# A change to a kernel

A Trainium2 kernel in raw Bass. Each change is traced through the code before it is run; then its result is given, and at the end why.

## The inputs

From the reference program:

~~~python
D_MODEL = 1024
BATCH = 1
SEQ = 1024
DEPTH = 1
CHUNK = 64
N_MIXERS = 2
N_FOX = (DEPTH + N_MIXERS - 1) // N_MIXERS
N_S5 = DEPTH // N_MIXERS
FOX_HEADS = 16
FOX_HEAD_DIM = 64
FOX_WIDTH = FOX_HEADS * FOX_HEAD_DIM
Q_BLOCK = 128
FORGET_BIAS_INIT = 2.0
S5_WIDTH = D_MODEL
S5_GROUP = 16
S5_GROUPS = S5_WIDTH // S5_GROUP
S5_STATE = 64
DT_MIN = 1e-3
DT_MAX = 1e-1
PLE_DIM = 256
RMS_EPS = 1e-6
NEG_INF = -1e30
kernel_name = "fox_s5_interleaved_sandwich_ple"
~~~

The reference program's inputs, by name, type and shape:

~~~text
x: float32 [1, 1024, 1024]
p: float32 [1, 1, 1024, 256]
ln_pre: float32 [1, 1024]
ln_post: float32 [1, 1024]
fox_w_in: float32 [1, 1024, 4112]
fox_b_f: float32 [1, 16]
fox_w_out: float32 [1, 1024, 1024]
s5_w_in: float32 [0, 1024, 2048]
s5_lambda_re: float32 [0, 64, 64]
s5_lambda_im: float32 [0, 64, 64]
s5_log_dt: float32 [0, 64]
s5_b_re: float32 [0, 64, 64, 16]
s5_b_im: float32 [0, 64, 64, 16]
s5_c_re: float32 [0, 64, 16, 64]
s5_c_im: float32 [0, 64, 16, 64]
s5_d: float32 [0, 1024]
s5_w_glu: float32 [0, 1024, 1024]
s5_b_glu: float32 [0, 1024]
s5_w_out: float32 [0, 1024, 1024]
ple_w_proj: float32 [1, 256, 1024]
ple_w_gate: float32 [1, 1024, 1024]
ple_b_gate: float32 [1, 1024]
~~~

## The kernel

This version passes the check below. Parts that the changes do not touch are left out, as marked.

~~~python
from contextlib import ExitStack
import numpy as np
import concourse.bass as bass
from concourse import mybir
from concourse.alu_op_type import AluOpType as ALU
F32 = mybir.dt.float32
F32R = mybir.dt.float32r
BF16 = mybir.dt.bfloat16
ACT = mybir.ActivationFunctionType
P = 128
D = 1024
T = 1024
KT = D // P
TT = T // P
HEADS = 16
HD = 64
PAIRS = HEADS // 2
QUADS = HEADS // 4
VC = 4 * HD + 4
PLE = 256
PK = PLE // P
EPS = 1e-6
NEG = -1e30
BIG = 3e38
HALF = 512
GW = 256
GROUPS = T // GW
UNITS = 2 * GROUPS
SCALE = HD ** -0.5
MMS = 3
W_HALF = (0, 1, 0)
M_HALF = (0, 0, 1)
BLOCK = KT * MMS
QK_BLOCKS = 4
U_Z = 2 * PAIRS
U_Y = U_Z + KT
U_G = U_Y + KT
U_END = U_G + KT
CHUNKS = [(g, r, c) for g in range(GROUPS) for r in range(2) for c in range(g + 1)]
NCH = len(CHUNKS)
LAG = CHUNKS.index((GROUPS - 1, 0, 0))
def chunks_until(g, r):
    return CHUNKS.index((g, r, g)) + 1
FILL = (6, 8, 10, 12, 12, 12, 12, 24)
FILL_TO = [sum(FILL[:j + 1]) for j in range(TT)]
def step_order(first=False, last=False):
    def chunks_of(j):
        g = GROUPS - 1 if j < 2 else (j - 2) // 2
        back = int(j < 2)
        return [] if first and back else [(back, n) for n, (a, r, _) in enumerate(CHUNKS) if (a, r) == (g, j % 2)]
    order, filled = [], 0
    def fill(until):
        nonlocal filled
        while filled < until and not last:
            m1 = min(until, (filled // BLOCK + 1) * BLOCK)
            order.append(("fill", filled, m1))
            filled = m1
            if filled % BLOCK == 0:
                order.append(("block", filled // BLOCK - 1))
    if first:
        fill(BLOCK)
    for j in range(TT):
        mine = chunks_of(j)
        following = chunks_of(j + 1) if j % 2 == 0 else []
        order.append(("logits", j))
        start, parts = filled, len(mine) + 1
        share = lambda q: start + max(0, FILL_TO[j] - start) * q // parts
        order.append(("take", j, 0))
        if j % 2 == 0 and mine:
            fill(share(1))
            order.append(("turn", *mine[0]))
        order += [("take", j, 1), ("exp", j, 0)]
        if j % 2:
            order.append(("scale", j - 1))
        for q, chunk in enumerate(mine):
            for ahead in (mine + following)[q + 1:q + 2]:
                order.append(("turn", *ahead))
            if q == 0:
                order.append(("exp", j, 1))
            fill(share(q + 2))
            order.append(("weigh", *chunk))
        if not mine:
            order.append(("exp", j, 1))
        fill(FILL_TO[j])
        if j % 2:
            order.append(("scale", j))
    return order
TAIL = [("turn", 0, LAG)] + [x for n in range(LAG, NCH) for x in
        ([("turn", 0, n + 1)] if n + 1 < NCH else []) +
        [("fill", (n - LAG) * 2 * BLOCK // (NCH - LAG), (n + 1 - LAG) * 2 * BLOCK // (NCH - LAG)), ("weigh", 0, n)]]
def key_width(j):
    w = (j + 1) * P
    return w, (1 if w <= HALF else 2)
PLACES = 4
PLACE_W = [(TT - PLACES + 1 + s) * P for s in range(PLACES)]
PLACE_AT = [sum(PLACE_W[:s]) for s in range(PLACES)]
HEAD_W = sum(PLACE_W)
def build(nc, x_nat, x_t, wv, w_all, w_ple, p_t, f_bias, g_pre, g_post, b_gate, scratch, out_t):
    with ExitStack() as ctx:
        def sb(name, shape, dt):
            return ctx.enter_context(nc.sbuf_tensor(name, shape, dt))
        def sem(name):
            return ctx.enter_context(nc.semaphore(name))
        xh = sb("xh", [P, KT, T], F32R)
        xl = sb("xl", [P, KT, T], F32R)
        qk = sb("qk", [P, 2, 4, T], F32R)
        vs = sb("vs", [P, TT, 2, P], F32R)
        pt = sb("pt", [P, 2, 2, 2, GW], F32R)
        wraw = sb("wraw", [P, KT * P], F32)
        wsp = sb("wsp", [P, 2, 2, KT * P], F32R)
        vo = sb("vo", [P, PAIRS, T], F32)
        lp = sb("lp", [P, 2 * HEAD_W], F32)
        cb = sb("cb", [P, 2, T], F32)
        rstd_b = sb("rstd_b", [P, T], F32)
# ... lines 115 to 125 left out
        rinv = sb("rinv", [P, 2 * TT], F32)
        oc = sb("oc", [P, 2, GW], F32)
        ps = ctx.enter_context(nc.psum_tensor("ps", [P, 8, HALF], F32))
        SB, TB, OB, PB = 0, 4, 6, 7
        g_pre_sb, g_post_sb, b_gate_sb = (vecs[:, i, :] for i in range(3))
        wv_raw = [lp[:, i * KT * VC:(i + 1) * KT * VC].rearrange("p (k n) -> p k n", k=KT) for i in range(2)]
        x_nat_sb = [lp[:, 2 * KT * VC:2 * KT * VC + D], cb[:, 0, :]]
        square_out = cb[:, 1, :]
        wv_sp = qk[:].rearrange("p a b t -> p (a b t)")[:, 0:KT * 2 * VC].rearrange("p (k h n) -> p k h n", k=KT, h=2)
        diag = lp[:, 2 * HEAD_W - TT * P:].rearrange("p (t n) -> p t n", t=TT)
        gate_work = [lp[0:HEADS, i * T:(i + 1) * T] for i in range(4)]
        work = [lp[:, i * T:(i + 1) * T] for i in range(2)]
        x_res = [lp[:, (2 + i) * T:(3 + i) * T] for i in range(2)]
# ... lines 139 to 142 left out
        def f32(ap):
            return ap.bitcast(F32)
        def banks(bank, n=2):
            return ps[:, bank:bank + n, :].rearrange("p b n -> p (b n)")
        def lp_at(r, j):
            at = r * HEAD_W + PLACE_AT[j % PLACES]
            return lp[:, at:at + (j + 1) * P]
# ... lines 150 to 155 left out
        p_in = [sem(f"p_in{i}") for i in range(PK)]
        (vecs_in, w_in, cb_in, gates_out) = map(sem, ("vecs_in", "w_in", "cb_in", "gates_out"))
        (zeros_set, const_set, x_hi, x_lo, wv_hi, wv_lo, wv_used, v_ready, v_used_act, v_used_dve) = map(sem, (
            "zeros_set", "const_set", "x_hi", "x_lo", "wv_hi", "wv_lo", "wv_used", "v_ready", "v_used_act", "v_used_dve"))
        (squares, col_act, col_dve, diag_set, rstd_spread, rstd_set, fl_turned, gate_act, gate_dve) = map(sem, (
            "squares", "col_act", "col_dve", "diag_set", "rstd_spread", "rstd_set", "fl_turned", "gate_act", "gate_dve"))
        (w_hi, w_lo, block_ready, block_scaled, block_hi, block_lo) = map(sem, (
            "w_hi", "w_lo", "block_ready", "block_scaled", "block_hi", "block_lo"))
        (logits_ready, logits_set, probs_set, sums_inverted, probs_scaled) = map(sem, (
            "logits_ready", "logits_set", "probs_set", "sums_inverted", "probs_scaled"))
        (turned, pt_hi, pt_lo, pv_done, o_copied, o_added, vs_hi, vs_lo) = map(sem, (
            "turned", "pt_hi", "pt_lo", "pv_done", "o_copied", "o_added", "vs_hi", "vs_lo"))
        (chunk_ready, z_scaled, z_sig, z_mul, oz_set, oz_hi, oz_lo, p_hi, p_lo) = map(sem, (
            "chunk_ready", "z_scaled", "z_sig", "z_mul", "oz_set", "oz_hi", "oz_lo", "p_hi", "p_lo"))
        (y_set, sq_set, sq_added, sum_ready, x1_scaled, x1_set, x1_hi, x1_lo) = map(sem, (
            "y_set", "sq_set", "sq_added", "sum_ready", "x1_scaled", "x1_set", "x1_hi", "x1_lo"))
        (ple_hi, ple_lo, ple_ready, g_sig, g_mul, g_add, sq_clear) = map(sem, (
            "ple_hi", "ple_lo", "ple_ready", "g_sig", "g_mul", "g_add", "sq_clear"))
        act_passed, dve_passed, pool_passed = map(sem, ("act_passed", "dve_passed", "pool_passed"))
        block = ctx.enter_context(nc.Block())
        def later(c):
            return not (isinstance(c, int) and c < 2)
        def wait_apart(eng, passed):
            eng.sem_inc(passed, 1)
        @block.sync
        def _(sp):
            def load_w(u, first=False):
                if not first:
                    sp.wait_ge(w_lo, u)
                sp.dma_start(wraw[:], w_all[bass.ds(u, 1), :, :].rearrange("o p n -> p (o n)")).then_inc(w_in, 16)
            def load_gates(pr):
                for r in range(2):
                    sp.dma_start(cb[:, r, :], scratch[bass.ds(pr * 2 + r, 1), :].to_broadcast([P, T])).then_inc(cb_in, 16)
            for i, v in enumerate((g_pre, g_post, b_gate)):
                sp.dma_start(vecs[:, i, :], v).then_inc(vecs_in, 16)
# ... lines 191 to 197 left out
            for t in range(TT):
                if t >= 2:
                    sp.wait_ge(squares, t - 1)
                sp.dma_start(x_nat_sb[t % 2], x_nat[t, :, :]).then_inc(x_nat_in[t % 2], 16)
            for c in range(2, QUADS):
                sp.wait_ge(wv_lo, (c - 1) * KT // 2)
                sp.dma_start(wv_raw[c % 2], wv[c, :, :, :]).then_inc(wv_in[c % 2], 16)
            load_w(1)
            sp.wait_ge(gate_dve, 6)
            sp.dma_start(scratch, gate_work[0]).then_inc(gates_out, 16)
            sp.wait_ge(gates_out, 16)
            load_gates(0)
            load_w(2)
            load_w(3)
            with sp.Fori(0, PAIRS - 1) as pr:
                load_w(pr * 2 + 4)
                load_w(pr * 2 + 5)
                sp.wait_ge(logits_set, (pr + 1) * 2 * TT)
                load_gates(pr + 1)
            sp.wait_ge(logits_set, PAIRS * 2 * TT)
            for k in range(PK):
                sp.dma_start(cb[:, k, :], p_t[k, :, :]).then_inc(p_in[k], 16)
            with sp.Fori(U_Z + 2, U_G + 2) as u:
                load_w(u)
            sp.wait_ge(sq_added, KT)
            def load_ple(c, par):
                if later(c):
                    sp.wait_ge(ple_lo, c - 1)
                sp.dma_start(ple_raw[par], w_ple[bass.ds(c, 1), :, :].rearrange("o p n -> p (o n)")).then_inc(ple_in[par], 16)
# ... lines 227 to 232 left out
            def store(c, par):
                sp.wait_ge(g_add, c + 1)
                sp.dma_start(out_t[bass.ds(c, 1), :, :].rearrange("o p n -> p (o n)"), work[par]).then_inc(out_done[par], 16)
# ... lines 236 to 245 left out
        def _(pool):
            nc.gpsimd.memset(zeros[:], 0.0).then_inc(zeros_set, 1)
            nc.gpsimd.memset(ones[:], 1.0).then_inc(const_set, 1)
            pool.wait_ge(zeros_set, 1)
            nc.gpsimd.affine_select(out=ident[:], in_=zeros[:], compare_op=ALU.not_equal, fill=1.0, base=0,
                                    pattern=[[-1, P]], channel_multiplier=1).then_inc(const_set, 1)
            nc.gpsimd.affine_select(out=mask16[:], in_=zeros[:], compare_op=ALU.is_ge, fill=NEG, base=0,
                                    pattern=[[-1, P]], channel_multiplier=1).then_inc(const_set, 1)
            pool.wait_ge(const_set, 2)
            nc.gpsimd.tensor_copy(ident16[:], ident[:]).then_inc(const_set, 1)
            def w_split(u, par):
                pool.wait_ge(w_hi, u + 1)
                nc.gpsimd.tensor_tensor(wsp[:, par, 1, :], wraw[:], f32(wsp[:, par, 0, :]), ALU.subtract).then_inc(w_lo, 1)
            for u in range(3):
                w_split(u, u % 2)
            def v_split(pr, first):
                if not first:
                    pool.wait_ge(o_added, pr * UNITS)
                for i, (t0, t1) in enumerate(((0, 2), (2, TT))):
                    pool.wait_ge(vs_hi, pr * 2 + i + 1)
                    src = vo[:, bass.ds(pr, 1), t0 * P:t1 * P].rearrange("p o (s d) -> p (o s) d", d=HD)
                    v = vs[:, t0:t1, :, :].rearrange("p t r d -> p (t r) d")
                    wait_apart(pool, pool_passed)
                    nc.gpsimd.tensor_tensor(v[:, :, HD:P], src, f32(v[:, :, 0:HD]), ALU.subtract).then_inc(vs_lo, 1)
            def o_add(pr, n, split):
                g, r, c = CHUNKS[n]
                if c < g:
                    return
                head = slice(HD * r, HD * r + HD)
                pool.wait_ge(*split)
                pool.wait_ge(o_copied, pr * UNITS + 2 * g + r + 1)
                dst = vo[head, bass.ds(pr, 1), g * GW:(g + 1) * GW].rearrange("p o n -> p (o n)")
                wait_apart(pool, pool_passed)
                nc.gpsimd.tensor_tensor(dst, oc[head, 0, :], oc[head, 1, :], ALU.add).then_inc(o_added, 1)
            def step(pr, first=False, last=False):
                for what, *a in step_order(first, last):
                    if what == "logits":
                        if a[0] == 0:
                            if not first:
                                pool.wait_ge(o_added, pr * UNITS - 2)
                            w_split(pr * 2 + 3, 1)
                            split = w_lo, pr * 2 + 4
                        if a[0] == 2:
                            v_split(pr, first)
                            split = vs_lo, pr * 2 + 2
                        if a[0] == 5 and not last:
                            pool.wait_ge(o_added, pr * UNITS + 3)
                            w_split(pr * 2 + 4, 0)
                            split = w_lo, pr * 2 + 5
                    elif what == "weigh":
                        o_add(pr - a[0], a[1], split)
# ... lines 297 to 304 left out
            def gate_o(c, par):
                w_split(c + U_Z + 2, par)
                pool.wait_ge(z_mul, c + 1)
                o = vo[:, bass.ds(c, 1), :].rearrange("p o n -> p (o n)")
                wait_apart(pool, pool_passed)
                nc.gpsimd.tensor_tensor(o, o, work[par], ALU.mult).then_inc(oz_set, 1)
            with pool.Fori(0, KT // 2) as i:
                for h in range(2):
# ... lines 313 to 316 left out
            for c in range(KT):
                pool.wait_ge(x_res_in[c % 2], (c // 2 + 1) * 16)
                pool.wait_ge(x1_scaled, c + 1)
                nc.gpsimd.tensor_tensor(vo[:, c, :], vo[:, c, :], x_res[c % 2], ALU.add).then_inc(x1_set, 1)
            with pool.Fori(0, KT // 2 - 1) as i:
                for h in range(2):
                    w_split(i * 2 + h + U_G + 2, h)
        @block.tensor
        def _(pe):
            mm = nc.tensor.matmul
            pe.wait_ge(const_set, 4)
            def v_chunk(c):
                for k in range(KT):
                    pe.wait_ge(x_lo, k + 1)
                    if k % 2 == 0:
                        pe.wait_ge(wv_lo, c * (KT // 2) + k // 2 + 1)
                    for t in range(TT):
                        if k == 0 and not isinstance(c, int):
                            pe.wait_ge((v_used_act, v_used_dve)[t % 2], (c - 1) * (TT // 2) + t // 2 + 1)
                        for n in range(MMS):
                            m = mm(ps[:, t, 0:VC], (xh, xl)[M_HALF[n]][:, k, t * P:(t + 1) * P], wv_sp[:, k, W_HALF[n], :],
                                   start=(k == 0 and n == 0), stop=(k == KT - 1 and n == MMS - 1))
                        if k == KT - 1:
                            m.then_inc(v_ready, 1)
                    if k % 2 and k < KT - 1:
                        m.then_inc(wv_used, 1)
            v_chunk(0)
            with pe.Fori(1, QUADS) as c:
                v_chunk(c)
            for used in (v_used_act, v_used_dve):
                pe.wait_ge(used, QUADS * TT // 2)
            def spread_rstd():
                for n in range(2):
                    m = mm(ps[:, 2 + n, :], ones[:], diag[:, 4 * n:4 * n + 4, :].rearrange("p t n -> p (t n)"),
                           start=True, stop=True)
                m.then_inc(rstd_spread, 1)
            for t in range(TT):
                m = nc.tensor.transpose(ps[0:HEADS, t // 4, (t % 4) * P:(t % 4 + 1) * P], fl[:, t, :], ident[:])
            m.then_inc(fl_turned, 1)
            pe.wait_ge(diag_set, 1)
            spread_rstd()
            def project(par, n, m0, m1, bank):
                for m in range(m0, m1):
                    k, e = divmod(m, MMS)
                    last = mm(ps[:, bank, :], wsp[:, par, W_HALF[e], k * P:(k + 1) * P],
                              (xh, xl)[M_HALF[e]][:, k, n * HALF:(n + 1) * HALF], start=(m == 0), stop=(m == BLOCK - 1))
                return last
            def qk_part(pr, f0, f1):
                b, m0 = divmod(f0, BLOCK)
                if m0 == 0:
                    if b % 2 == 0:
                        pe.wait_ge(w_lo, pr * 2 + b // 2 + 1)
                    if not (isinstance(pr, int) and pr == 0 and b == 0):
                        pe.wait_ge(block_lo, pr * QK_BLOCKS + b)
                last = project(b // 2, b % 2, m0, m0 + f1 - f0, PB)
                if m0 + f1 - f0 == BLOCK:
                    last.then_inc(block_ready, 1)
            for b in range(QK_BLOCKS):
                qk_part(0, b * BLOCK, (b + 1) * BLOCK)
            def logits(pr, par, j, first):
                w, nb = key_width(j)
                part = w // nb
                cols = max(part, 2 * P)
                if j == 0:
                    pe.wait_ge(block_lo, (pr + 1) * QK_BLOCKS)
                if not first:
                    pe.wait_ge(logits_set, pr * 2 * TT + 2 * j)
                for e in range(MMS):
                    for b in range(nb):
                        for r in range(2):
                            head = slice(HD * r, HD * r + HD)
                            mm(ps[:, SB + 2 * r + b, 0:cols], qk[head, par, W_HALF[e], j * P:(j + 1) * P],
                               qk[head, par, 2 + M_HALF[e], b * part:b * part + cols],
                               start=(e == 0), stop=(e == MMS - 1 and b < nb - 1), skip_group_check=True)
                for r in range(2):
                    mm(ps[:, SB + 2 * r + nb - 1, part - P:part], ident16[:], mask16[:], start=False, stop=True,
                       skip_group_check=True).then_inc(logits_ready, 1)
            def turn(pr, n):
                g, r, c = CHUNKS[n]
# ... lines 396 to 420 left out
            def step(pr, par, first=False, last=False):
                for what, *a in step_order(first, last):
                    if what == "logits":
                        logits(pr, par, a[0], first and a[0] == 0)
                    elif what == "turn":
                        turn(pr - a[0], a[1])
                    elif what == "fill":
                        qk_part(pr + 1, a[0], a[1])
                    elif what == "weigh":
                        weigh(pr - a[0], a[1])
# ... lines 431 to 448 left out
            def whole(u, par, split=None):
                pe.wait_ge(w_lo, u + 1)
                for n in range(2):
                    for k in range(KT):
                        if split is not None and n == 0:
                            pe.wait_ge(split, k + 1)
                        last = project(par, n, k * MMS, (k + 1) * MMS, 2 * par + n)
                last.then_inc(chunk_ready, 1)
# ... lines 457 to 472 left out
            def embed(c, par):
                pe.wait_ge(ple_lo, c + 1)
                for n in range(2):
                    for m in range(PK * MMS):
                        k, e = divmod(m, MMS)
                        last = mm(ps[:, 4 + 2 * par + n, :], ple_sp[:, par, W_HALF[e], k * P:(k + 1) * P],
                                  p_sp[:, M_HALF[e], k, n * HALF:(n + 1) * HALF],
                                  start=(m == 0), stop=(m == PK * MMS - 1))
                last.then_inc(ple_ready, 1)
# ... lines 482 to 496 left out
        def _(act):
            A = nc.scalar.activation
            act.wait_ge(vecs_in, 4 * 16)
            def wv_split(c, par, kk, c_int):
                if kk == 0:
                    act.wait_ge(wv_in[par], (c_int // 2 + 1) * 16)
                if c_int > 0:
                    if kk < KT // 2 - 1:
                        act.wait_ge(wv_used, (c_int - 1) * (KT // 2 - 1) + kk + 1)
                    else:
                        act.wait_ge(v_ready, c_int * TT)
                A(wv_sp[:, 2 * kk:2 * kk + 2, 0, :], wv_raw[par][:, 2 * kk:2 * kk + 2, :], ACT.Copy).then_inc(wv_hi, 1)
            for k in range(KT):
                act.wait_ge(x_in[k], 16)
                A(xh[:, k, :], vo[:, k, :], ACT.Copy, scale=g_pre_sb[:, k:k + 1]).then_inc(x_hi, 1)
                if k % 2 == 0:
                    wv_split(0, 0, k // 2, 0)
            for t in range(TT):
                act.wait_ge(x_nat_in[t % 2], (t // 2 + 1) * 16)
                if t > 0:
                    act.wait_ge(squares, t)
                A(square_out, x_nat_sb[t % 2], ACT.Square, accum_out=col[:, 0, t:t + 1]).then_inc(squares, 1)
            def root(which):
                act.wait_ge(col_dve, which * 5 + 1)
                A(col[:, 3, :], col[:, 1, :], ACT.Ln).then_inc(col_act, 1)
                act.wait_ge(col_act, which * 2 + 1)
                A(col[:, 2, :], col[:, 3, :], ACT.Exp, scale=-0.5).then_inc(col_act, 1)
            root(0)
            for c in range(QUADS):
                if c + 1 < QUADS:
                    for kk in range(KT // 2 - 1):
                        wv_split(c + 1, (c + 1) % 2, kk, c + 1)
                if c == 0:
                    act.wait_ge(col_dve, 5)
                for t in range(0, TT, 2):
                    act.wait_ge(v_ready, c * TT + t + 1)
                    A(vo[:, 2 * c:2 * c + 2, t * P:(t + 1) * P], ps[:, t, 0:2 * P].rearrange("p (a n) -> p a n", a=2),
                      ACT.Copy, scale=col[:, 2, t:t + 1])
                    A(fl[:, t, 4 * c:4 * c + 4], ps[:, t, 2 * P:VC], ACT.Copy, scale=col[:, 2, t:t + 1]).then_inc(v_used_act, 1)
                if c + 1 < QUADS:
                    wv_split(c + 1, (c + 1) % 2, KT // 2 - 1, c + 1)
            def w_split(u, par, before, count):
                act.wait_ge(w_in, (u + 1) * 16)
                if before is not None:
                    act.wait_ge(before, count)
                A(wsp[:, par, 0, :], wraw[:], ACT.Copy).then_inc(w_hi, 1)
            w_split(0, 0, None, 0)
            w_split(1, 1, None, 0)
            act.wait_ge(gate_dve, 2)
            A(gate_work[2], gate_work[2], ACT.Exp).then_inc(gate_act, 1)
            act.wait_ge(gate_act, 1)
            A(gate_work[3], gate_work[2], ACT.Ln, bias=1.0).then_inc(gate_act, 1)
            def block_split(pr, par, b):
                act.wait_ge(block_scaled, pr * QK_BLOCKS + b + 1)
                A(qk[:, par, 2 * (b // 2), (b % 2) * HALF:(b % 2 + 1) * HALF], ps[:, PB, :], ACT.Copy).then_inc(block_hi, 1)
            for b in range(QK_BLOCKS):
                block_split(0, 0, b)
                if b == 1:
                    w_split(2, 0, block_ready, 2)
            def exp(pr, j, r):
                act.wait_ge(logits_set, pr * 2 * TT + 2 * j + r + 1)
                A(lp_at(r, j), lp_at(r, j), ACT.Exp, scale=-1.0, bias=nmax[:, 2 * j + r:2 * j + r + 1],
                  accum_out=rsum[:, 2 * j + r:2 * j + r + 1]).then_inc(probs_set, 1)
            def turned_hi(pr, n):
                act.wait_ge(turned, pr * NCH + n + 1)
                if not isinstance(pr, int) or pr * NCH + n >= 2:
                    act.wait_ge(pv_done, pr * NCH + n - 1)
                A(pt[:, n % 2, 0, :, :], ps[:, TB + n % 2, :].rearrange("p (i n) -> p i n", i=2), ACT.Copy).then_inc(pt_hi, 1)
            def o_copy(pr, n):
                g, r, c = CHUNKS[n]
                if c < g:
                    return
                unit = pr * UNITS + 2 * g + r
                act.wait_ge(pv_done, pr * NCH + n + 1)
                if not isinstance(pr, int) or unit >= 2:
                    act.wait_ge(o_added, unit - 1)
                head = slice(HD * r, HD * r + HD)
                A(oc[head, 0, :], ps[0:HD, OB, 0:GW], ACT.Copy)
                A(oc[head, 1, :], ps[HD:P, OB, 0:GW], ACT.Copy).then_inc(o_copied, 1)
            def v_split(pr, first):
                if not first:
                    act.wait_ge(pv_done, pr * NCH)
                for t0, t1 in ((0, 2), (2, TT)):
                    src = vo[:, bass.ds(pr, 1), t0 * P:t1 * P].rearrange("p o (s d) -> p (o s) d", d=HD)
                    wait_apart(act, act_passed)
                    A(vs[:, t0:t1, :, 0:HD].rearrange("p t r d -> p (t r) d"), src, ACT.Copy).then_inc(vs_hi, 1)
            def step(pr, par, first=False, last=False):
                for what, *a in step_order(first, last):
                    if what == "logits":
                        if a[0] == 0:
                            w_split(pr * 2 + 3, 1, block_ready, (pr + 1) * QK_BLOCKS)
                        if a[0] == 2:
                            v_split(pr, first)
                        if a[0] == 5 and not last:
                            w_split(pr * 2 + 4, 0, block_ready, (pr + 1) * QK_BLOCKS + 2)
                    elif what == "exp":
                        exp(pr, *a)
                    elif what == "turn":
                        turned_hi(pr - a[0], a[1])
                    elif what == "block":
                        block_split(pr + 1, 1 - par, a[0])
                    elif what == "weigh":
                        o_copy(pr - a[0], a[1])
            act.wait_ge(v_used_dve, QUADS * TT // 2)
            act.wait_ge(v_used_act, QUADS * TT // 2)
            step(0, 0, first=True)
            with act.Fori(0, (PAIRS - 2) // 2) as i:
# ... lines 604 to 608 left out
                    turned_hi(PAIRS - 1, a[1])
                elif what == "weigh":
                    o_copy(PAIRS - 1, a[1])
            def z_chunk(c, par):
                act.wait_ge(chunk_ready, c + 1)
                w_split(c + U_Z + 2, par, None, 0)
                act.wait_ge(z_scaled, c + 1)
                if later(c):
                    act.wait_ge(oz_set, c - 1)
                A(work[par], banks(2 * par), ACT.Sigmoid).then_inc(z_sig, 1)
            act.wait_ge(o_copied, PAIRS * UNITS)
            z_chunk(0, 0)
            z_chunk(1, 1)
            for k in range(PK):
                act.wait_ge(p_in[k], 16)
                A(p_sp[:, 0, k, :], cb[:, k, :], ACT.Copy).then_inc(p_hi, 1)
            with act.Fori(1, KT // 2) as i:
                for h in range(2):
                    z_chunk(i * 2 + h, h)
            for k in range(KT):
                act.wait_ge(oz_set, k + 1)
                A(xh[:, k, :], vo[:, k, :], ACT.Copy).then_inc(oz_hi, 1)
            def y_chunk(c, par):
                act.wait_ge(chunk_ready, c + KT + 1)
                y = vo[:, bass.ds(c, 1), :].rearrange("p o n -> p (o n)")
                wait_apart(act, act_passed)
                A(y, banks(2 * par), ACT.Copy).then_inc(y_set, 1)
                w_split(c + U_Y + 2, par, None, 0)
                act.wait_ge(y_set, c + 1)
                if later(c):
                    act.wait_ge(sq_added, c - 1)
                wait_apart(act, act_passed)
                A(work[par], y, ACT.Square).then_inc(sq_set, 1)
# ... lines 642 to 647 left out
            def ple_split(c, par):
                act.wait_ge(ple_in[par], (c - par + 2) * 8)
                if later(c):
                    act.wait_ge(ple_ready, c - 1)
                A(ple_sp[:, par, 0, :], ple_raw[par], ACT.Copy).then_inc(ple_hi, 1)
# ... lines 653 to 675 left out
        def _(dve):
            tt, ts, stt = nc.vector.tensor_tensor, nc.vector.tensor_scalar, nc.vector.scalar_tensor_tensor
            def lo(out, whole, hi, done):
                tt(out, whole, f32(hi), ALU.subtract).then_inc(done, 1)
            def factors(which, sums, ready, count):
                n = which * 5
                mean, factor, work_ = (col[:, i, :] for i in (1, 2, 3))
                dve.wait_ge(ready, count)
                ts(mean, sums, 1.0 / D, EPS, ALU.mult, ALU.add).then_inc(col_dve, 1)
                dve.wait_ge(col_act, which * 2 + 2)
                tt(work_, factor, factor, ALU.mult).then_inc(col_dve, 1)
                dve.wait_ge(col_dve, n + 2)
                tt(work_, work_, mean, ALU.mult).then_inc(col_dve, 1)
                dve.wait_ge(col_dve, n + 3)
                ts(work_, work_, -0.5, 1.5, ALU.mult, ALU.add).then_inc(col_dve, 1)
                dve.wait_ge(col_dve, n + 4)
                tt(factor, factor, work_, ALU.mult).then_inc(col_dve, 1)
                dve.wait_ge(col_dve, n + 5)
                dve.wait_ge(const_set, 4)
                tt(diag, ident[:, None, :].to_broadcast([P, TT, P]), factor[:, :, None].to_broadcast([P, TT, P]),
                   ALU.mult).then_inc(diag_set, 1)
            dve.wait_ge(vecs_in, 4 * 16)
            def wv_lo_part(c, kk):
                dve.wait_ge(wv_hi, c * (KT // 2) + kk + 1)
                k = slice(2 * kk, 2 * kk + 2)
                lo(wv_sp[:, k, 1, :], wv_raw[c % 2][:, k, :], wv_sp[:, k, 0, :], wv_lo)
            for k in range(KT):
                dve.wait_ge(x_hi, k + 1)
                stt(out=xl[:, k, :], in0=vo[:, k, :], scalar=g_pre_sb[:, k:k + 1], in1=f32(xh[:, k, :]),
                    op0=ALU.mult, op1=ALU.subtract).then_inc(x_lo, 1)
                if k % 2 == 0:
                    wv_lo_part(0, k // 2)
            factors(0, col[:, 0, :], squares, TT)
            for c in range(QUADS):
                if c + 1 < QUADS:
                    for kk in range(KT // 2 - 1):
                        wv_lo_part(c + 1, kk)
                for t in range(1, TT, 2):
                    dve.wait_ge(v_ready, c * TT + t + 1)
                    ts(vo[:, 2 * c:2 * c + 2, t * P:(t + 1) * P], ps[:, t, 0:2 * P].rearrange("p (a n) -> p a n", a=2),
                       col[:, 2, t:t + 1], None, ALU.mult)
                    ts(fl[:, t, 4 * c:4 * c + 4], ps[:, t, 2 * P:VC], col[:, 2, t:t + 1], None, ALU.mult).then_inc(v_used_dve, 1)
                if c + 1 < QUADS:
                    wv_lo_part(c + 1, KT // 2 - 1)
            w0, w1, w2, w3 = gate_work
            dve.wait_ge(fl_turned, 1)
            ts(w1, ps[0:HEADS, 0:2, :].rearrange("p b n -> p (b n)"), bf[:], None, ALU.add).then_inc(gate_dve, 1)
            dve.wait_ge(gate_dve, 1)
            stt(out=w2, in0=w1, scalar=-1.0, in1=w1, op0=ALU.mult, op1=ALU.min).then_inc(gate_dve, 1)
            dve.wait_ge(rstd_spread, 1)
            nc.vector.tensor_copy(rstd_b[:], banks(2)).then_inc(rstd_set, 1)
            dve.wait_ge(gate_act, 2)
            stt(out=w2, in0=w1, scalar=0.0, in1=w3, op0=ALU.min, op1=ALU.subtract).then_inc(gate_dve, 1)
            nc.vector.memset(w0, 1.0).then_inc(gate_dve, 1)
            dve.wait_ge(gate_dve, 4)
            nc.vector.tensor_tensor_scan(w1, w0, w2, 0.0, ALU.mult, ALU.add).then_inc(gate_dve, 1)
            dve.wait_ge(gate_dve, 5)
            ts(w0, w1, -1.0 / SCALE, None, ALU.mult).then_inc(gate_dve, 1)
            def block_scale(pr, b):
                dve.wait_ge(block_ready, pr * QK_BLOCKS + b + 1)
                tt(ps[:, PB, :], ps[:, PB, :], rstd_b[:, (b % 2) * HALF:(b % 2 + 1) * HALF], ALU.mult).then_inc(block_scaled, 1)
            def block_rest(pr, par, b):
                dve.wait_ge(block_hi, pr * QK_BLOCKS + b + 1)
                half = slice((b % 2) * HALF, (b % 2 + 1) * HALF)
                lo(qk[:, par, 2 * (b // 2) + 1, half], ps[:, PB, :], qk[:, par, 2 * (b // 2), half], block_lo)
            dve.wait_ge(rstd_set, 1)
            for b in range(QK_BLOCKS):
                block_scale(0, b)
                block_rest(0, 0, b)
            def take(pr, j, r, first):
                w, nb = key_width(j)
                if j == 0 and r == 0:
                    dve.wait_ge(cb_in, (pr + 1) * 32)
                if j >= PLACES:
                    dve.wait_ge(turned, pr * NCH + chunks_until((j - PLACES) // 2, r))
                elif not first:
                    dve.wait_ge(turned, (pr - 1) * NCH + chunks_until((j + PLACES) // 2, r))
                dve.wait_ge(logits_ready, pr * 2 * TT + 2 * j + r + 1)
                wait_apart(dve, dve_passed)
                src = ps[:, SB + 2 * r:SB + 2 * r + nb, 0:w // nb]
                nc.vector.tensor_tensor_reduce(
                    out=lp_at(r, j).rearrange("p (b n) -> p b n", b=nb), in0=src,
                    in1=cb[:, r, 0:w].rearrange("p (b n) -> p b n", b=nb), scale=-SCALE, scalar=BIG,
                    op0=ALU.add, op1=ALU.min, accum_out=nmax[:, 2 * j + r:2 * j + r + 1]).then_inc(logits_set, 1)
            def scale(pr, j):
                for r in range(2):
                    n = 2 * j + r
                    dve.wait_ge(probs_set, pr * 2 * TT + n + 1)
                    nc.vector.reciprocal(rinv[:, n:n + 1], rsum[:, n:n + 1]).then_inc(sums_inverted, 1)
                for r in range(2):
                    n = 2 * j + r
                    dve.wait_ge(sums_inverted, pr * 2 * TT + n + 1)
                    ts(lp_at(r, j), lp_at(r, j), rinv[:, n:n + 1], None, ALU.mult).then_inc(probs_scaled, 1)
            def turned_lo(pr, n):
                dve.wait_ge(pt_hi, pr * NCH + n + 1)
                lo(pt[:, n % 2, 1, :, :], ps[:, TB + n % 2, :].rearrange("p (i n) -> p i n", i=2), pt[:, n % 2, 0, :, :], pt_lo)
            def step(pr, par, first=False, last=False):
                waiting = None
                for what, *a in step_order(first, last):
                    if what == "take":
                        take(pr, *a, first)
                    elif what == "scale":
                        scale(pr, a[0])
                    elif what == "turn":
                        turned_lo(pr - a[0], a[1])
                    elif what == "block":
                        block_scale(pr + 1, a[0])
                        waiting = a[0]
                        continue
                    elif what == "fill" and waiting is None:
                        continue
                    if waiting is not None:
                        block_rest(pr + 1, 1 - par, waiting)
                        waiting = None
                if waiting is not None:
                    block_rest(pr + 1, 1 - par, waiting)
            step(0, 0, first=True)
            with dve.Fori(0, (PAIRS - 2) // 2) as i:
                step(i * 2 + 1, 1)
                step(i * 2 + 2, 0)
            step(PAIRS - 1, (PAIRS - 1) % 2, last=True)
            for what, *a in TAIL:
                if what == "turn":
                    turned_lo(PAIRS - 1, a[1])
            def z_chunk(c, par):
                z = banks(2 * par)
                dve.wait_ge(chunk_ready, c + 1)
                tt(z, z, rstd_b[:], ALU.mult).then_inc(z_scaled, 1)
                dve.wait_ge(z_sig, c + 1)
                tt(work[par], z, work[par], ALU.mult).then_inc(z_mul, 1)
            z_chunk(0, 0)
            z_chunk(1, 1)
            for k in range(PK):
                dve.wait_ge(p_hi, k + 1)
                lo(p_sp[:, 1, k, :], cb[:, k, :], p_sp[:, 0, k, :], p_lo)
            with dve.Fori(1, KT // 2) as i:
                for h in range(2):
                    z_chunk(i * 2 + h, h)
            for k in range(KT):
                dve.wait_ge(oz_hi, k + 1)
                lo(xl[:, k, :], vo[:, k, :], xh[:, k, :], oz_lo)
            nc.vector.memset(sq_sum, 0.0).then_inc(sq_clear, 1)
            dve.wait_ge(sq_clear, 1)
            def y_chunk(c, par):
                dve.wait_ge(sq_set, c + 1)
                if not (isinstance(c, int) and c == 0):
                    dve.wait_ge(sq_added, c)
                tt(sq_sum, sq_sum, work[par], ALU.add).then_inc(sq_added, 1)
            y_chunk(0, 0)
            y_chunk(1, 1)
# ... lines 826 to 829 left out
            def ple_split(c, par):
                dve.wait_ge(ple_hi, c + 1)
                lo(ple_sp[:, par, 1, :], ple_raw[par], ple_sp[:, par, 0, :], ple_lo)
# ... lines 833 to 861 left out
def chunks_of_columns(w):
    k, n = w.shape
    return np.ascontiguousarray(w.reshape(k // P, P, n // P, P).transpose(2, 1, 0, 3).reshape(n // P, P, k))
def kernel(**inputs):
# ... lines 866 to 868 left out
    x, w_in = a["x"][0], a["fox_w_in"][0]
# ... lines 870 to 873 left out
    qk = np.stack([q, k], axis=1).reshape(2 * PAIRS, P, D)
# ... lines 875 to 890 left out
    aps = {n: nc.dram_tensor(n, v.shape, F32, kind="ExternalInput").ap() for n, v in arrays.items()}
    scratch = nc.dram_tensor("scratch", (HEADS, T), F32, kind="Internal").ap()
    out_t = nc.dram_tensor("out_t", (KT, P, T), F32, kind="ExternalOutput").ap()
# ... lines 894 to 898 left out
~~~

## The check

Each version is built for the chip and then run in the instruction-level simulator with its race detector on. The run must end, and the outputs must be finite and agree with the reference within bounds. A version can fail by a data race, a semaphore race, a deadlock, NaN or inf, wrong values, a read of memory that it has not written, or a refusal by the build. The simulator fills memory that was never written with NaN and refuses most reads of bytes that still belong to an earlier tile. The race detector takes semaphore waits and drains, with what follows from them, as order. Queue order serves between TensorE's matmuls and transposes, except in the row-tile case below; on another engine it does not order a compute instruction's write after an earlier compute instruction's read, whatever the distance. It also counts as data races, when nothing orders them, two engines on one PSUM bank and 32-partition quadrant, reads included; two matmuls from different row tiles of one tiling mode into one bank and quadrant; and two Pool instructions in which different Q7 cores both read or both write the same 16 partitions, the cores being counted from each operand's start partition. A wait on an engine's compute instruction covers its earlier compute instructions. Most reads of SBUF or PSUM bytes last written under another tensor's name are refused, padding included.

## Change 1, to the kernel above

~~~diff
--- before.py
+++ after.py
@@ -129,6 +129,7 @@
         SB, TB, OB, PB = 0, 4, 6, 7
         g_pre_sb, g_post_sb, b_gate_sb = (vecs[:, i, :] for i in range(3))
         wv_raw = [lp[:, i * KT * VC:(i + 1) * KT * VC].rearrange("p (k n) -> p k n", k=KT) for i in range(2)]
+        x_sum = [cb[:, 0, :], cb[:, 1, :], lp[:, 2 * KT * VC:2 * KT * VC + T]]
         x_nat_sb = [lp[:, 2 * KT * VC:2 * KT * VC + D], cb[:, 0, :]]
         square_out = cb[:, 1, :]
         wv_sp = qk[:].rearrange("p a b t -> p (a b t)")[:, 0:KT * 2 * VC].rearrange("p (k h n) -> p k h n", k=KT, h=2)
@@ -159,14 +160,14 @@
             "zeros_set", "const_set", "x_hi", "x_lo", "wv_hi", "wv_lo", "wv_used", "v_ready", "v_used_act", "v_used_dve"))
         (squares, col_act, col_dve, diag_set, rstd_spread, rstd_set, fl_turned, gate_act, gate_dve) = map(sem, (
             "squares", "col_act", "col_dve", "diag_set", "rstd_spread", "rstd_set", "fl_turned", "gate_act", "gate_dve"))
-        (w_hi, w_lo, block_ready, block_scaled, block_hi, block_lo) = map(sem, (
-            "w_hi", "w_lo", "block_ready", "block_scaled", "block_hi", "block_lo"))
+        (w_hi, w_lo, block_ready, block_hi, block_lo, x_summed, x_scaled) = map(sem, (
+            "w_hi", "w_lo", "block_ready", "block_hi", "block_lo", "x_summed", "x_scaled"))
         (logits_ready, logits_set, probs_set, sums_inverted, probs_scaled) = map(sem, (
             "logits_ready", "logits_set", "probs_set", "sums_inverted", "probs_scaled"))
         (turned, pt_hi, pt_lo, pv_done, o_copied, o_added, vs_hi, vs_lo) = map(sem, (
             "turned", "pt_hi", "pt_lo", "pv_done", "o_copied", "o_added", "vs_hi", "vs_lo"))
-        (chunk_ready, z_scaled, z_sig, z_mul, oz_set, oz_hi, oz_lo, p_hi, p_lo) = map(sem, (
-            "chunk_ready", "z_scaled", "z_sig", "z_mul", "oz_set", "oz_hi", "oz_lo", "p_hi", "p_lo"))
+        (chunk_ready, z_sig, z_mul, oz_set, oz_hi, oz_lo, p_hi, p_lo) = map(sem, (
+            "chunk_ready", "z_sig", "z_mul", "oz_set", "oz_hi", "oz_lo", "p_hi", "p_lo"))
         (y_set, sq_set, sq_added, sum_ready, x1_scaled, x1_set, x1_hi, x1_lo) = map(sem, (
             "y_set", "sq_set", "sq_added", "sum_ready", "x1_scaled", "x1_set", "x1_hi", "x1_lo"))
         (ple_hi, ple_lo, ple_ready, g_sig, g_mul, g_add, sq_clear) = map(sem, (
@@ -206,6 +207,7 @@
             sp.wait_ge(gate_dve, 6)
             sp.dma_start(scratch, gate_work[0]).then_inc(gates_out, 16)
             sp.wait_ge(gates_out, 16)
+            sp.wait_ge(x_lo, 2 * KT)
             load_gates(0)
             load_w(2)
             load_w(3)
@@ -256,7 +258,18 @@
             def w_split(u, par):
                 pool.wait_ge(w_hi, u + 1)
                 nc.gpsimd.tensor_tensor(wsp[:, par, 1, :], wraw[:], f32(wsp[:, par, 0, :]), ALU.subtract).then_inc(w_lo, 1)
-            for u in range(3):
+            pool.wait_ge(squares, TT)
+            for k in range(KT):
+                if k < KT - 2:
+                    pool.wait_ge(wv_used, (QUADS - 1) * (KT // 2 - 1) + k // 2 + 1)
+                else:
+                    pool.wait_ge(v_ready, QUADS * TT)
+                if k >= 3:
+                    pool.wait_ge(x_lo, KT + k - 2)
+                nc.gpsimd.tensor_tensor(x_sum[k % 3], f32(xh[:, k, :]), f32(xl[:, k, :]), ALU.add).then_inc(x_summed, 1)
+                if k == 4:
+                    w_split(0, 0)
+            for u in range(1, 3):
                 w_split(u, u % 2)
             def v_split(pr, first):
                 if not first:
@@ -325,13 +338,13 @@
         def _(pe):
             mm = nc.tensor.matmul
             pe.wait_ge(const_set, 4)
-            def v_chunk(c):
+            def v_chunk(c, after=False):
                 for k in range(KT):
                     pe.wait_ge(x_lo, k + 1)
                     if k % 2 == 0:
                         pe.wait_ge(wv_lo, c * (KT // 2) + k // 2 + 1)
                     for t in range(TT):
-                        if k == 0 and not isinstance(c, int):
+                        if k == 0 and after:
                             pe.wait_ge((v_used_act, v_used_dve)[t % 2], (c - 1) * (TT // 2) + t // 2 + 1)
                         for n in range(MMS):
                             m = mm(ps[:, t, 0:VC], (xh, xl)[M_HALF[n]][:, k, t * P:(t + 1) * P], wv_sp[:, k, W_HALF[n], :],
@@ -340,21 +353,25 @@
                             m.then_inc(v_ready, 1)
                     if k % 2 and k < KT - 1:
                         m.then_inc(wv_used, 1)
-            v_chunk(0)
-            with pe.Fori(1, QUADS) as c:
-                v_chunk(c)
-            for used in (v_used_act, v_used_dve):
-                pe.wait_ge(used, QUADS * TT // 2)
             def spread_rstd():
                 for n in range(2):
                     m = mm(ps[:, 2 + n, :], ones[:], diag[:, 4 * n:4 * n + 4, :].rearrange("p t n -> p (t n)"),
                            start=True, stop=True)
                 m.then_inc(rstd_spread, 1)
+            v_chunk(0)
+            v_chunk(1, after=True)
+            pe.wait_ge(diag_set, 1)
+            for used in (v_used_act, v_used_dve):
+                pe.wait_ge(used, TT // 2 + 2)
+            spread_rstd()
+            pe.wait_ge(rstd_set, 1)
+            with pe.Fori(2, QUADS) as c:
+                v_chunk(c, after=True)
+            for used in (v_used_act, v_used_dve):
+                pe.wait_ge(used, QUADS * TT // 2)
             for t in range(TT):
                 m = nc.tensor.transpose(ps[0:HEADS, t // 4, (t % 4) * P:(t % 4 + 1) * P], fl[:, t, :], ident[:])
             m.then_inc(fl_turned, 1)
-            pe.wait_ge(diag_set, 1)
-            spread_rstd()
             def project(par, n, m0, m1, bank):
                 for m in range(m0, m1):
                     k, e = divmod(m, MMS)
@@ -366,18 +383,25 @@
                 if m0 == 0:
                     if b % 2 == 0:
                         pe.wait_ge(w_lo, pr * 2 + b // 2 + 1)
-                    if not (isinstance(pr, int) and pr == 0 and b == 0):
-                        pe.wait_ge(block_lo, pr * QK_BLOCKS + b)
+                    pe.wait_ge(block_lo, pr * QK_BLOCKS + b)
                 last = project(b // 2, b % 2, m0, m0 + f1 - f0, PB)
                 if m0 + f1 - f0 == BLOCK:
                     last.then_inc(block_ready, 1)
             for b in range(QK_BLOCKS):
-                qk_part(0, b * BLOCK, (b + 1) * BLOCK)
+                if b % 2 == 0:
+                    pe.wait_ge(w_lo, b // 2 + 1)
+                for k in range(KT):
+                    if b == 0:
+                        pe.wait_ge(x_lo, KT + k + 1)
+                    last = project(b // 2, b % 2, k * MMS, (k + 1) * MMS, 4 + b)
+                last.then_inc(block_ready, 1)
             def logits(pr, par, j, first):
                 w, nb = key_width(j)
                 part = w // nb
                 cols = max(part, 2 * P)
                 if j == 0:
+                    pe.wait_ge(block_lo, (pr + 1) * QK_BLOCKS - 1)
+                if j == TT // 2:
                     pe.wait_ge(block_lo, (pr + 1) * QK_BLOCKS)
                 if not first:
                     pe.wait_ge(logits_set, pr * 2 * TT + 2 * j)
@@ -521,11 +545,17 @@
                 A(col[:, 3, :], col[:, 1, :], ACT.Ln).then_inc(col_act, 1)
                 act.wait_ge(col_act, which * 2 + 1)
                 A(col[:, 2, :], col[:, 3, :], ACT.Exp, scale=-0.5).then_inc(col_act, 1)
+            def x_split(k):
+                act.wait_ge(x_scaled, k + 1)
+                A(xh[:, k, :], x_sum[k % 3], ACT.Copy).then_inc(x_hi, 1)
             root(0)
             for c in range(QUADS):
                 if c + 1 < QUADS:
                     for kk in range(KT // 2 - 1):
                         wv_split(c + 1, (c + 1) % 2, kk, c + 1)
+                else:
+                    for k in range(KT - 2):
+                        x_split(k)
                 if c == 0:
                     act.wait_ge(col_dve, 5)
                 for t in range(0, TT, 2):
@@ -541,16 +571,18 @@
                     act.wait_ge(before, count)
                 A(wsp[:, par, 0, :], wraw[:], ACT.Copy).then_inc(w_hi, 1)
             w_split(0, 0, None, 0)
+            for k in (KT - 2, KT - 1):
+                x_split(k)
             w_split(1, 1, None, 0)
             act.wait_ge(gate_dve, 2)
             A(gate_work[2], gate_work[2], ACT.Exp).then_inc(gate_act, 1)
             act.wait_ge(gate_act, 1)
             A(gate_work[3], gate_work[2], ACT.Ln, bias=1.0).then_inc(gate_act, 1)
-            def block_split(pr, par, b):
-                act.wait_ge(block_scaled, pr * QK_BLOCKS + b + 1)
-                A(qk[:, par, 2 * (b // 2), (b % 2) * HALF:(b % 2 + 1) * HALF], ps[:, PB, :], ACT.Copy).then_inc(block_hi, 1)
+            def block_split(pr, par, b, bank):
+                act.wait_ge(block_ready, pr * QK_BLOCKS + b + 1)
+                A(qk[:, par, 2 * (b // 2), (b % 2) * HALF:(b % 2 + 1) * HALF], ps[:, bank, :], ACT.Copy).then_inc(block_hi, 1)
             for b in range(QK_BLOCKS):
-                block_split(0, 0, b)
+                block_split(0, 0, b, 4 + b)
                 if b == 1:
                     w_split(2, 0, block_ready, 2)
             def exp(pr, j, r):
@@ -594,7 +626,7 @@
                     elif what == "turn":
                         turned_hi(pr - a[0], a[1])
                     elif what == "block":
-                        block_split(pr + 1, 1 - par, a[0])
+                        block_split(pr + 1, 1 - par, a[0], PB)
                     elif what == "weigh":
                         o_copy(pr - a[0], a[1])
             act.wait_ge(v_used_dve, QUADS * TT // 2)
@@ -612,7 +644,6 @@
             def z_chunk(c, par):
                 act.wait_ge(chunk_ready, c + 1)
                 w_split(c + U_Z + 2, par, None, 0)
-                act.wait_ge(z_scaled, c + 1)
                 if later(c):
                     act.wait_ge(oz_set, c - 1)
                 A(work[par], banks(2 * par), ACT.Sigmoid).then_inc(z_sig, 1)
@@ -706,7 +737,19 @@
                 if k % 2 == 0:
                     wv_lo_part(0, k // 2)
             factors(0, col[:, 0, :], squares, TT)
+            def x_scale(k):
+                dve.wait_ge(x_summed, k + 1)
+                tt(x_sum[k % 3], x_sum[k % 3], rstd_b[:], ALU.mult).then_inc(x_scaled, 1)
+            def x_rest(k):
+                dve.wait_ge(x_hi, KT + k + 1)
+                lo(xl[:, k, :], x_sum[k % 3], xh[:, k, :], x_lo)
             for c in range(QUADS):
+                if c == QUADS - 1:
+                    for k in range(KT - 1):
+                        if k < KT - 2:
+                            x_scale(k)
+                        if k:
+                            x_rest(k - 1)
                 if c + 1 < QUADS:
                     for kk in range(KT // 2 - 1):
                         wv_lo_part(c + 1, kk)
@@ -715,15 +758,20 @@
                     ts(vo[:, 2 * c:2 * c + 2, t * P:(t + 1) * P], ps[:, t, 0:2 * P].rearrange("p (a n) -> p a n", a=2),
                        col[:, 2, t:t + 1], None, ALU.mult)
                     ts(fl[:, t, 4 * c:4 * c + 4], ps[:, t, 2 * P:VC], col[:, 2, t:t + 1], None, ALU.mult).then_inc(v_used_dve, 1)
+                if c == 1:
+                    dve.wait_ge(rstd_spread, 1)
+                    nc.vector.tensor_copy(rstd_b[:], banks(2)).then_inc(rstd_set, 1)
+                    dve.wait_ge(rstd_set, 1)
                 if c + 1 < QUADS:
                     wv_lo_part(c + 1, KT // 2 - 1)
+            for k in (KT - 2, KT - 1):
+                x_scale(k)
+                x_rest(k)
             w0, w1, w2, w3 = gate_work
             dve.wait_ge(fl_turned, 1)
             ts(w1, ps[0:HEADS, 0:2, :].rearrange("p b n -> p (b n)"), bf[:], None, ALU.add).then_inc(gate_dve, 1)
             dve.wait_ge(gate_dve, 1)
             stt(out=w2, in0=w1, scalar=-1.0, in1=w1, op0=ALU.mult, op1=ALU.min).then_inc(gate_dve, 1)
-            dve.wait_ge(rstd_spread, 1)
-            nc.vector.tensor_copy(rstd_b[:], banks(2)).then_inc(rstd_set, 1)
             dve.wait_ge(gate_act, 2)
             stt(out=w2, in0=w1, scalar=0.0, in1=w3, op0=ALU.min, op1=ALU.subtract).then_inc(gate_dve, 1)
             nc.vector.memset(w0, 1.0).then_inc(gate_dve, 1)
@@ -731,17 +779,12 @@
             nc.vector.tensor_tensor_scan(w1, w0, w2, 0.0, ALU.mult, ALU.add).then_inc(gate_dve, 1)
             dve.wait_ge(gate_dve, 5)
             ts(w0, w1, -1.0 / SCALE, None, ALU.mult).then_inc(gate_dve, 1)
-            def block_scale(pr, b):
-                dve.wait_ge(block_ready, pr * QK_BLOCKS + b + 1)
-                tt(ps[:, PB, :], ps[:, PB, :], rstd_b[:, (b % 2) * HALF:(b % 2 + 1) * HALF], ALU.mult).then_inc(block_scaled, 1)
-            def block_rest(pr, par, b):
+            def block_rest(pr, par, b, bank):
                 dve.wait_ge(block_hi, pr * QK_BLOCKS + b + 1)
                 half = slice((b % 2) * HALF, (b % 2 + 1) * HALF)
-                lo(qk[:, par, 2 * (b // 2) + 1, half], ps[:, PB, :], qk[:, par, 2 * (b // 2), half], block_lo)
-            dve.wait_ge(rstd_set, 1)
+                lo(qk[:, par, 2 * (b // 2) + 1, half], ps[:, bank, :], qk[:, par, 2 * (b // 2), half], block_lo)
             for b in range(QK_BLOCKS):
-                block_scale(0, b)
-                block_rest(0, 0, b)
+                block_rest(0, 0, b, 4 + b)
             def take(pr, j, r, first):
                 w, nb = key_width(j)
                 if j == 0 and r == 0:
@@ -770,7 +813,6 @@
                 dve.wait_ge(pt_hi, pr * NCH + n + 1)
                 lo(pt[:, n % 2, 1, :, :], ps[:, TB + n % 2, :].rearrange("p (i n) -> p i n", i=2), pt[:, n % 2, 0, :, :], pt_lo)
             def step(pr, par, first=False, last=False):
-                waiting = None
                 for what, *a in step_order(first, last):
                     if what == "take":
                         take(pr, *a, first)
@@ -779,16 +821,7 @@
                     elif what == "turn":
                         turned_lo(pr - a[0], a[1])
                     elif what == "block":
-                        block_scale(pr + 1, a[0])
-                        waiting = a[0]
-                        continue
-                    elif what == "fill" and waiting is None:
-                        continue
-                    if waiting is not None:
-                        block_rest(pr + 1, 1 - par, waiting)
-                        waiting = None
-                if waiting is not None:
-                    block_rest(pr + 1, 1 - par, waiting)
+                        block_rest(pr + 1, 1 - par, a[0], PB)
             step(0, 0, first=True)
             with dve.Fori(0, (PAIRS - 2) // 2) as i:
                 step(i * 2 + 1, 1)
@@ -800,7 +833,6 @@
             def z_chunk(c, par):
                 z = banks(2 * par)
                 dve.wait_ge(chunk_ready, c + 1)
-                tt(z, z, rstd_b[:], ALU.mult).then_inc(z_scaled, 1)
                 dve.wait_ge(z_sig, c + 1)
                 tt(work[par], z, work[par], ALU.mult).then_inc(z_mul, 1)
             z_chunk(0, 0)
~~~

### Trace

1. Hunks in order.
   - New `x_sum`: three [128, 1024] views on `cb[:, 0]`, `cb[:, 1]` and `lp[:, 4160:5184]`.
   - Semaphores: `block_scaled` and `z_scaled` go; `x_summed` and `x_scaled` come.
   - Sync: `sp.wait_ge(x_lo, 2 * KT)` before `load_gates(0)`.
   - Pool: a loop over k adds `xh` and `xl` into `x_sum[k % 3]`, with `w_split(0, 0)` inside at `k == 4`; the old loop now starts at u=1.
   - PE: `v_chunk` takes `after`; chunk 1 is unrolled; `spread_rstd` moves between chunks 1 and 2; first projections go to banks 4 to 7 with per-k `x_lo` waits; `logits` waits on `block_lo` in two stages.
   - ACT: `x_split`, six calls at c=3 and two after `w_split(0, ...)`; `block_split` takes a bank and waits `block_ready`; `z_scaled` wait gone.
   - DVE: `x_scale` and `x_rest`; the `rstd_b` copy moves to c=1; `block_scale`, the `waiting` logic and the z scaling go.

2. Do the `x_sum` views collide with live bytes? KT*VC = 2080, so `wv_raw` covers 0..4160. HEAD_W = 640+768+896+1024 = 3328, so `diag` starts at 6656-1024 = 5632. `x_sum[2]` is 4160..5184, clear of both, and of `gate_work` at 0..4096. The earlier users are `x_nat_sb` and `square_out`; `pool.wait_ge(squares, TT)` follows all eight Square instructions and the DMAs they waited for. The bytes are free when Pool writes them.

3. Moved `spread_rstd`. It writes banks 2 and 3 after `pe.wait_ge(used, TT // 2 + 2)`, that is 6 on each counter. ACT reaches 4 in chunk 0, then t=0 and t=2 of chunk 1 give 6; DVE reaches 6 after t=1 and t=3. Bank 2 is read by ACT at t=2 and bank 3 by DVE at t=3, so both are drained. `diag` is covered by `diag_set`, signalled by `factors` before DVE's quad loop.
   DVE at c=1 finishes t=7, waits `rstd_spread`, copies `banks(2)`, and increments `rstd_set`. PE waits `rstd_set` before chunk 2 rewrites those banks. Does this close a cycle? PE's chunk 2 needs `wv_lo` 9 and up. Those parts depend on `wv_hi` and wait for nothing beyond chunk 1's matmuls and `rstd_spread`. There is none, and the two engines never share bank 2 or 3 unsynchronised here.

4. Pool's guards against PE still reading `xh` and `xl`. `wv_used` rises by 3 per quad, at k=1, 3, 5. In quad 3, k=0,1 wait for 9+0+1 = 10, k=2,3 for 11, k=4,5 for 12, and k=6,7 for `v_ready` 32. The increments ride on the last matmul of the odd k, and the Trainium skill's TensorE page states that matmuls complete in program order. ACT overwrites `xh[:, k]` only after `x_scaled` k+1, itself after `x_summed` k+1. The write order is sound.
   Reuse of a slot: k=3 waits `x_lo` >= 9, which `x_rest(0)` gives (8 initial increments plus one). k=4 waits 10, from `x_rest(1)`. These are right too.

5. Now the rotation by hand. Pool for k=0: wait `wv_used` 10, add, `x_summed` = 1. k=1: 2. k=2: `x_summed` = 3. DVE at c=3 runs `x_scale(0)`, `x_scale(1)`, `x_rest(0)`, `x_scale(2)`, `x_rest(1)`, and so on; ACT runs `x_split(0)`, `x_split(1)`, and so on. `x_rest(0)` needs `x_hi` 9, from `x_split(0)`, which needs only `x_scaled` 1. So `x_lo` reaches 9 and Pool does k=3; it reaches 10 and Pool does k=4, `x_summed` = 5. PE's quad 3 supplies `wv_used` 12, as it needs wv parts already split during c=2.

6. After the k=4 add, Pool enters `w_split(0, 0)`, whose first line is `pool.wait_ge(w_hi, u + 1)`, so `w_hi` >= 1. Who raises `w_hi` first? Only `A(wsp[:, par, 0, :], wraw[:], ACT.Copy).then_inc(w_hi, 1)` in ACT's `w_split`, whose first call is `w_split(0, 0, None, 0)`. That call stands after the whole `for c in range(QUADS)` loop.
   What must ACT finish before it? At c=3 the `else` branch runs `for k in range(KT - 2): x_split(k)`, k = 0..5, ahead of the c=3 copies. `x_split(5)` waits `x_scaled` >= 6.
   `x_scaled` 6 comes from DVE's `x_scale(5)`, which starts with `dve.wait_ge(x_summed, 6)`. `x_summed` 6 is Pool's k=5 add, placed after the `w_split(0, 0)` on which Pool is standing.

7. Can anything break that ring? ACT's queue from its start through the quad loop is printed in full, and no other `w_hi` increment lies there. `w_hi` is raised by no printed instruction on another engine. The `wraw` load and `w_in` do not matter, since ACT stops before `w_split`. Pool cannot issue k=5 while its queue waits at the semaphore: the skill gives Pool a strict FIFO queue, and the wait is in Pool's own stream. Ring: Pool (`w_hi` 1) on ACT; ACT (`x_scaled` 6) on DVE; DVE (`x_summed` 6) on Pool. `w_hi` is 0, `x_scaled` 5, `x_summed` 5, for ever. Had the inserted call come one trip later, at `k == 5`, `x_summed` would be 6 first; at 4 it is one short.

8. Remaining places. `load_gates(0)` waits `x_lo` 16, after the last reader of `cb`. First projections at banks 4 to 7: PE waits all `v_used` values before them, and banks 0 and 1 hold the transposes. `logits` for j<4 touches only the first 512 columns of queries and keys, blocks b=0 and b=2, covered by `block_lo` 3; j=4 waits for 4. `block_rest` takes one PSUM input and one SBUF input, legal for VectorE. In `turn` and `weigh`, left out, nothing is judged. None of these is reached before the ring stops.

9. Weighing: before the stop, every access traced is ordered, with `x_sum` and banks 2 and 3 guarded. The three-engine cycle holds on every schedule, as it depends only on queue order and counts. The forecast is a hang during the first rescale of x, at Pool's `w_split(0, 0)`.

Verdict before the run: it deadlocks (chance of passing: 3 in 100).

### Result

The version deadlocked.

~~~text
DeadlockException: Deadlock detected!
simulate(): machine quiescent with 30 timeline(s) still parked — deadlock:
  core 0 I-1262: parked on SemWait { wait: SyncWait { sync_type: semaphore, id: 132, ant_name: Some("v_used_act"), wait_mode: sem_ge_imm, wait_value: Some(16), wait_reg: None }, receive_overhead_ns: 12 }
  core 0 I-262: parked on SemWait { wait: SyncWait { sync_type: semaphore, id: 143, ant_name: Some("w_hi"), wait_mode: sem_ge_imm, wait_value: Some(1), wait_reg: None }, receive_overhead_ns: 35 }
  core 0 I-4034: parked on SemWait { wait: SyncWait { sync_type: semaphore, id: 149, ant_name: Some("x_scaled"), wait_mode: sem_ge_imm, wait_value: Some(6), wait_reg: None }, receive_overhead_ns: 8 }
[cut]
~~~

## Trying a fix

Steps 6 and 7 found it. I-262 is Pool's `w_hi` 1 wait and I-4034 is ACT's `x_scaled` 6 wait; I-1262's `v_used_act` 16 follows, as ACT never reaches its quad 3 copies. The repair must place Pool's k=5 add before the split.

~~~diff
--- before.py
+++ after.py
@@ -268,5 +268,5 @@
                     pool.wait_ge(x_lo, KT + k - 2)
                 nc.gpsimd.tensor_tensor(x_sum[k % 3], f32(xh[:, k, :]), f32(xl[:, k, :]), ALU.add).then_inc(x_summed, 1)
-                if k == 4:
+                if k == 5:
                     w_split(0, 0)
             for u in range(1, 3):
~~~

The k=5 add needs `wv_used` 12 and `x_lo` 11, neither of which needs `w_hi`. It frees `x_scale(5)`, `x_split(5)`, the quad 3 copies and `w_hi` 1. ACT asks for `x_scaled` 7 only after that split, so k=6 may follow it. Slot reuse is unchanged. The risk is a race or PSUM fault that the hang hid, perhaps through left-out `turn` or `weigh` lines; the printed guards appear complete, so a pass is likely. Chance of passing: 88 in 100.

The patched version passed the check.

The run confirms that with the split after the k = 5 add the ring is gone and that no race or wrong value stood behind it in the check; the patched version was not run on a chip. The patch cures the fault. It gives up only the earlier place of one Pool split, by one sum. Another place to mend, untested, is ACT: its first `w_split`, with the definition moved up, ahead of `x_split(5)`. The try's sentence that the repair must place Pool's k=5 add before the split was therefore too strong. That other place rests on the first load of `wraw`, which is in left-out lines.

## Why change 1 failed

The rule comes from the code: in a ring of in-order queues, no wait may stand ahead of an increment that the awaited engine needs first. In the kernel before the change, Pool's early `w_hi` wait held up nothing that ACT needed before its first `w_split`, since Pool made no sums then. A chip would hang too, since its queues also issue in order.

The trace in hindsight. Step 6 decided it, and steps 6 and 7 hold: ACT's first `w_hi` increment stands behind `x_split(5)`, and Pool's sixth sum behind the `w_hi` wait. Step 7's remark that at `k == 5` `x_summed` would be 6 first is what the patched version bears out.

Recounted and in agreement: `wv_used` 10, 11 and 12, `v_ready` 32, `x_lo` 9 and 10, the used count 6, and `diag` at 5632. The patched version keeps the `x_sum` slots and the moved `spread_rstd`, so steps 2 to 4 are borne out for that check. Step 8 left `turn` and `weigh` unjudged, as they are left out.

To carry over. When a wait for another engine is inserted into a producer loop, compare the trip at which it stands with how many products that engine's queue consumes before the increment being awaited. Here six were consumed and five had been made.
